# A change to a kernel

A Trainium2 kernel in Tile. Each change is traced through the code before it is run; then its result is given, and at the end why.

## The inputs

From the reference program:

~~~python
D_MODEL = 1024
BATCH = 1
SEQ = 512
DEPTH = 1
CHUNK = 64
Q_BLOCK = 128
HEAD_DIM = 64
N_HEADS_DSA = 8
N_HEADS_SB = 8
IDX_HEADS = 8
IDX_DIM = 64
TOPK_MAX = 256
N_REL_BUCKETS = 32
REL_MAX_DIST = 128
D_FF = 2816
CONV_WIDTH = 3
LN_EPS = 1e-5
DEEPNORM_ALPHA = (2.0 * DEPTH) ** 0.25
DEEPNORM_BETA = (8.0 * DEPTH) ** -0.25
WIDTH_DSA = N_HEADS_DSA * HEAD_DIM
WIDTH_SB = N_HEADS_SB * HEAD_DIM
IN_SIZES = (WIDTH_DSA, WIDTH_DSA, WIDTH_DSA, IDX_HEADS * IDX_DIM, IDX_DIM, IDX_HEADS,
            WIDTH_SB, WIDTH_SB, WIDTH_SB, D_MODEL, D_MODEL)
N_IN = sum(IN_SIZES)
IN_OFFSETS = tuple(int(o) for o in np.cumsum(IN_SIZES)[:-1])
kernel_name = 'hybrid_dsa_stickbreak_convffn_deepnorm'
_drawn_inputs = setup_inputs
def setup_inputs(seed: int = 0) -> dict:
    key = jax.random.key(seed)
    ks = jax.random.split(key, 16)
    f32 = jnp.float32
    nrm = lambda k, shape, scale: jax.random.normal(k, shape, f32) * scale
    return {
        'x': nrm(ks[0], (BATCH, SEQ, D_MODEL), 1.0),
        'rel_bias': nrm(ks[1], (N_REL_BUCKETS, N_HEADS_DSA), 0.5),
        'w_in': nrm(ks[2], (DEPTH, D_MODEL, N_IN), D_MODEL ** -0.5),
        'b_gates': nrm(ks[3], (DEPTH, 2, D_MODEL), 0.02),
        'w_branch_dsa': nrm(ks[4], (DEPTH, WIDTH_DSA, D_MODEL), WIDTH_DSA ** -0.5),
        'w_branch_sb': nrm(ks[5], (DEPTH, WIDTH_SB, D_MODEL), WIDTH_SB ** -0.5),
        'w_out': nrm(ks[6], (DEPTH, D_MODEL, D_MODEL), DEEPNORM_BETA * D_MODEL ** -0.5),
        'ln1_g': 1.0 + nrm(ks[7], (DEPTH, D_MODEL), 0.02),
        'ln1_b': nrm(ks[8], (DEPTH, D_MODEL), 0.02),
        'w_ffn_in': nrm(ks[9], (DEPTH, D_MODEL, 2 * D_FF), D_MODEL ** -0.5),
        'conv_w': nrm(ks[10], (DEPTH, CONV_WIDTH, D_FF), CONV_WIDTH ** -0.5),
        'conv_b': nrm(ks[11], (DEPTH, D_FF), 0.02),
        'w_ffn_out': nrm(ks[12], (DEPTH, D_FF, D_MODEL), DEEPNORM_BETA * D_FF ** -0.5),
        'ln2_g': 1.0 + nrm(ks[13], (DEPTH, D_MODEL), 0.02),
        'ln2_b': nrm(ks[14], (DEPTH, D_MODEL), 0.02),
    }
def setup_inputs(seed=0):
    import zlib
    import numpy as np
    out = dict(_drawn_inputs(seed))
    spreads = {}
    factors = {'rel_bias': 2.856,
     'b_gates': 33.916,
     'ln1_g': 2.73,
     'ln1_b': 2.835,
     'conv_b': 8.0,
     'ln2_g': 7.491,
     'ln2_b': 7.867}
    for name, (base, spread) in spreads.items():
        noise = np.random.default_rng([zlib.crc32(name.encode()), seed]).standard_normal(out[name].shape)
        drawn = base * np.exp(spread * noise) if base else spread * noise
        out[name] = __import__('jax').numpy.asarray(drawn.astype(out[name].dtype))
    for name, factor in factors.items():
        out[name] = (out[name] * factor).astype(out[name].dtype)
    return out
~~~

## The kernel

This version passes the check below.

~~~python
import math
from contextlib import ExitStack
import numpy as np
import concourse.bass as bass
import concourse.tile as tile
from concourse import mybir
from concourse.masks import make_identity
from concourse._compat import with_exitstack
F32 = mybir.dt.float32
F32R = mybir.dt.float32r
AF = mybir.ActivationFunctionType
ALU = mybir.AluOpType
PSUM = bass.MemoryType.PSUM
S = 512
D = 1024
DFF = 2816
H = 8
NB = 4
KC = D // 128
FC = DFF // 128
NREL = 640
ALPHA = 2.0 ** 0.25
EPS = 1e-5
NSEL = 128
BIG = 1.0e30
INVALID = -3.0e38
TAKEN = -3.3e38
FILL = ("vs qs0 ks0 qs1 ks1 qs2 ks2 gb0 gb1 qs3 ks3 gb2 gb3 qa0 ka0 gb4 qa1 ka1 va gb5 bs0 bs1 qa2 ka2 gb6 gb7 bs2 bs3 "
        "qa3 ka3 ga0 ga1 ga2 ga3 ga4 ga5").split()
GAP = 15
EARLY = 4
TKEYS = [t for t in FILL if t[:-1] in ("qs", "ks", "qa", "ka", "gb", "ga")]
TKEYS += [f"ga{n}" for n in range(8) if f"ga{n}" not in TKEYS]
POOL_LO = [t for t in FILL if t[:-1] in ("qs", "ks", "gb")] + ["qa0", "ka0"]
POOL_LO += [f"va{g}" for g in range(4)] + [f"d1b_{i}" for i in (0, 1, 2, 7)]
OFF = {0: 0, 2: 128, 3: 512, 1: 1024}
ATT = 1280
def r32(ap):
    return ap.bitcast(F32)
class Stream:
    def __init__(self, nc, raw, ring, pieces, ahead_load, ahead_split, place=None, lo_on_pool=()):
        self.nc, self.raw, self.ring, self.pieces = nc, raw, ring, pieces
        self.place = {} if place is None else place
        self.lo_on_pool = set(lo_on_pool)
        self.al, self.asp = ahead_load, ahead_split
        self.loaded, self.split, self.used = {}, {}, 0
        self.nl = self.ns = 0
    def _advance(self, upto):
        nc = self.nc
        n = len(self.pieces)
        while self.nl < min(n, upto + self.al):
            key, src = self.pieces[self.nl]
            w = src.shape[-1]
            t = self.raw.tile([128, 1024], F32, tag="raw", name=f"raw_{self.nl}")
            nc.sync.dma_start(t[:, :w], src)
            self.loaded[self.nl] = (t, w)
            self.nl += 1
        while self.ns < min(n, upto + self.asp, self.nl):
            t, w = self.loaded.pop(self.ns)
            key = self.pieces[self.ns][0]
            if key in self.place:
                hi, lo = self.place[key](key)
            else:
                hi = self.ring.tile([128, 1024], F32R, tag="whi", name=f"whi_{self.ns}")
                lo = self.ring.tile([128, 1024], F32R, tag="wlo", name=f"wlo_{self.ns}")
            nc.scalar.activation(hi[:, :w], t[:, :w], AF.Copy)
            eng = nc.gpsimd if key in self.lo_on_pool else nc.vector
            eng.tensor_sub(lo[:, :w], t[:, :w], r32(hi[:, :w]))
            self.split[self.ns] = (hi, lo)
            self.ns += 1
    def get(self, key):
        i = self.used
        assert self.pieces[i][0] == key, (self.pieces[i][0], key)
        self._advance(i + 1)
        self.used += 1
        return self.split.pop(i)
@with_exitstack
def tile_block(ctx: ExitStack, tc: tile.TileContext, xT, xN, w_qi, w_ki, w_t, w_v, w_br, w_o, w_fi, w_fo,
               bg, cw, rel, onehot, lnp, out):
    nc = tc.nc
    def close(p):
        p.__exit__(None, None, None)
    def open_pool(name, side=None, **kw):
        c = tc.tile_pool(name=name, bufs=1, side=side, **kw)
        return c, c.__enter__()
    cst = ctx.enter_context(tc.tile_pool(name="cst", bufs=1))
    rawp = ctx.enter_context(tc.tile_pool(name="rawp", bufs=3))
    ring = ctx.enter_context(tc.tile_pool(name="ring", bufs=3))
    psA = ctx.enter_context(tc.tile_pool(name="psA", bufs=4, space=PSUM))
    psB = ctx.enter_context(tc.tile_pool(name="psB", bufs=4, space=PSUM))
    xc, xp = open_pool("xp", side="right")
    bc, bp = open_pool("bp")
    def pa(name):
        return psA.tile([128, 512], F32, tag="A", name=name)
    def pb(name):
        return psB.tile([128, 512], F32, tag="B", name=name)
    order = [(f"qi{k}", w_qi[k]) for k in range(KC)]
    def pieces(t):
        if t == "ki":
            return [(t, w_ki)]
        if t in ("vs", "va"):
            return [(f"{t}{g}", w_v[t == "va", g]) for g in range(4)]
        if t[:-1] in ("bs", "ba"):
            return [(t, w_br[t[:-1] == "bs", int(t[-1])])]
        return [(t, w_t[TKEYS.index(t)])] if t in TKEYS else []
    for t in ["ki"] + FILL:
        order += pieces(t)
    for p in range(4):
        order += pieces(f"ba{p}")
        for n in (2 * p, 2 * p + 1):
            if f"ga{n}" not in FILL:
                order += pieces(f"ga{n}")
    order += [(f"wo{k}", w_o[k]) for k in range(KC)]
    for f in range(FC):
        order.append((f"u{f}", w_fi[2 * f]))
        order.append((f"g{f}", w_fi[2 * f + 1]))
        if f >= 1 and f % 2 == 1:
            order.append((f"d0_{f//2}", w_fo[0, f // 2]))
    order += [(f"d1a_{i}", w_fo[1, i]) for i in range(FC // 2)]
    again = (0, 1, 2, 7)
    order += [(f"d1b_{i}", w_fo[1, i]) for i in again]
    place = {}
    st = Stream(nc, rawp, ring, order, 3, 3, place, POOL_LO)
    ident = cst.tile([128, 128], F32, name="ident")
    make_identity(nc, ident)
    first = bp.tile([128, 512], F32, name="first")
    nc.gpsimd.memset(first, 0.0)
    nc.gpsimd.affine_select(first, first, pattern=[[1, 512]], compare_op=ALU.not_equal, fill=1.0,
                            base=-383, channel_multiplier=-1)
    mhalf = cst.tile([128, 1], F32, name="mhalf")
    nc.gpsimd.memset(mhalf, -0.5)
    nc.scalar.activation(mhalf, mhalf, AF.Sigmoid)
    nc.gpsimd.memset(mhalf, -0.5)
    bgt = cst.tile([128, 16], F32, name="bgt")
    cwt = cst.tile([128, FC, 4], F32, name="cwt")
    xh, xl = [], []
    qps = [pa(f"qi_ps{n}") for n in range(4)]
    for k in range(KC):
        xr = bp.tile([128, 512], F32, tag="k", bufs=4, name=f"xr{k}")
        nc.sync.dma_start(xr, xT[k * 128:(k + 1) * 128, :])
        h = xp.tile([128, 512], F32R, tag="xh", bufs=KC, name=f"xh{k}")
        l = xp.tile([128, 512], F32R, tag="xl", bufs=KC, name=f"xl{k}")
        nc.scalar.activation(h, xr, AF.Copy)
        nc.vector.tensor_sub(l, xr, r32(h))
        xh.append(h)
        xl.append(l)
        wh, wl = st.get(f"qi{k}")
        for n in range(4):
            c = slice(n * 128, n * 128 + 128)
            nc.tensor.matmul(qps[n], wh[:, c], h, start=(k == 0), stop=False)
            nc.tensor.matmul(qps[n], wh[:, c], l, start=False, stop=False)
            nc.tensor.matmul(qps[n], wl[:, c], h, start=False, stop=(k == KC - 1))
    nc.gpsimd.dma_start(bgt, bg)
    nc.gpsimd.dma_start(cwt.rearrange("p a b -> p (a b)"), cw)
    oh = bp.tile([32, NREL], F32, tag="beta", bufs=2, name="oh")
    rb = cst.tile([32, H], F32, name="rb")
    nc.gpsimd.dma_start(oh, onehot)
    nc.gpsimd.dma_start(rb, rel)
    line = bp.tile([H, NREL], F32, tag="beta", bufs=2, name="line")
    for a, b in ((0, 512), (512, NREL)):
        ps = pb("line_ps")
        nc.tensor.matmul(ps[:H, :b - a], rb, oh[:, a:b], start=True, stop=True)
        nc.scalar.activation(line[:, a:b], ps[:H, :b - a], AF.Copy, scale=-1.0)
    s_line = nc.dram_tensor("s_line", (H, NREL), F32, kind="Internal").ap()
    s_win = nc.dram_tensor("s_win", (H, 128, 512), F32, kind="Internal").ap()
    nc.gpsimd.dma_start(s_line, line)
    nc.gpsimd.dma_start(s_win, bass.AP(tensor=s_line.tensor, offset=s_line.offset + 127,
                                       ap=[[NREL, H], [-1, 128], [1, 512]]))
    def proj_t(key, M=128):
        wh, wl = st.get(key)
        ps = pa(f"{key}_ps")
        for k in range(KC):
            c = slice(k * M, k * M + M)
            nc.tensor.matmul(ps[:M], wh[:, c], xh[k], start=(k == 0), stop=False)
            nc.tensor.matmul(ps[:M], wh[:, c], xl[k], start=False, stop=False)
            nc.tensor.matmul(ps[:M], wl[:, c], xh[k], start=False, stop=(k == KC - 1))
            yield 3
        return ps
    def whole(gen):
        try:
            while True:
                next(gen)
        except StopIteration as e:
            return e.value
    def stack_hl(ps, tag, bufs, name):
        a = bp.tile([128, 512], F32R, tag=tag, bufs=bufs, name=f"{name}a")
        b = bp.tile([128, 512], F32R, tag=tag, bufs=bufs, name=f"{name}b")
        nc.scalar.activation(a[0:64], ps[0:64], AF.Copy)
        nc.scalar.activation(b[64:128], ps[64:128], AF.Copy)
        nc.vector.tensor_sub(a[64:128], ps[0:64], r32(a[0:64]))
        nc.vector.tensor_sub(b[0:64], ps[64:128], r32(b[64:128]))
        return a, b
    def stack_dup(ps, scale, name):
        a = bp.tile([128, 2, 512], F32R, tag="q", bufs=4, name=f"{name}a")
        b = bp.tile([128, 2, 512], F32R, tag="q", bufs=4, name=f"{name}b")
        for t, own, oth in ((a, slice(0, 64), slice(64, 128)), (b, slice(64, 128), slice(0, 64))):
            nc.scalar.activation(t[own, 0], ps[own], AF.Copy, scale=scale)
            nc.vector.scalar_tensor_tensor(t[own, 1], ps[own], scale, r32(t[own, 0]), op0=ALU.mult, op1=ALU.subtract)
            nc.scalar.dma_start(r32(t[oth]), r32(t[own]))
        return a, b
    def proj_v(which, name):
        pss = [pa(f"{name}_ps{i}") for i in range(NB)]
        for g in range(4):
            wh, wl = st.get(f"{which}{g}")
            for kk in range(2):
                k = 2 * g + kk
                c = slice(kk * 512, kk * 512 + 512)
                for i in range(NB):
                    r = slice(i * 128, i * 128 + 128)
                    nc.tensor.matmul(pss[i], xh[k][:, r], wh[:, c], start=(k == 0), stop=False)
                    nc.tensor.matmul(pss[i], xh[k][:, r], wl[:, c], start=False, stop=False)
                    nc.tensor.matmul(pss[i], xl[k][:, r], wh[:, c], start=False, stop=(k == KC - 1))
                    yield 3
        vt = []
        for i in range(NB):
            v = bp.tile([128, H, 2, 64], F32R, tag="v", bufs=4, name=f"{name}{i}")
            src = pss[i].rearrange("p (h d) -> p h d", h=H)
            nc.scalar.activation(v[:, :, 0, :], src, AF.Copy)
            nc.vector.tensor_sub(v[:, :, 1, :], src, r32(v[:, :, 0, :]))
            vt.append(v)
        return vt
    qi, index = [], {}
    def idx_queries():
        for n in range(4):
            a = xp.tile([128, 512], F32R, tag="m", bufs=8, name=f"qi{n}a")
            b = xp.tile([128, 512], F32R, tag="m", bufs=8, name=f"qi{n}b")
            ps = qps[n]
            nc.scalar.activation(a[0:64], ps[0:64], AF.Copy)
            nc.scalar.activation(b[64:128], ps[64:128], AF.Copy)
            nc.vector.tensor_sub(a[64:128], ps[0:64], r32(a[0:64]))
            nc.vector.tensor_sub(b[0:64], ps[64:128], r32(b[64:128]))
            qi.extend((a, b))
    def idx_keys():
        ps = whole(proj_t("ki", M=72))
        kih = bp.tile([128, 512], F32R, tag="pt", bufs=8, name="kih")
        kil = bp.tile([128, 512], F32R, tag="pt", bufs=8, name="kil")
        wiT = bp.tile([8, 512], F32, tag="pt", bufs=8, name="wiT")
        nc.scalar.activation(wiT, ps[64:72], AF.Copy, scale=float(H) ** -0.5)
        for r in (slice(0, 64), slice(64, 128)):
            nc.scalar.activation(kih[r], ps[0:64], AF.Copy)
            nc.vector.tensor_sub(kil[r], ps[0:64], r32(kih[0:64]))
        wi = cst.tile([128, 3, H], F32, name="wi")
        ps = pb("wi_ps")
        for j in (1, 2, 3):
            nc.tensor.transpose(ps[:, (j - 1) * H:j * H], wiT[:, j * 128:j * 128 + 128], ident[:H, :H])
        nc.vector.tensor_copy(wi.rearrange("p a b -> p (a b)"), ps[:, :3 * H])
        index["k"] = kih, kil, wi
    score = {j: bp.tile([128, 128 * (j + 1)], F32, name=f"score{j}") for j in (1, 2, 3)}
    def idx_scores():
        kih, kil, wi = index["k"]
        for h in range(H):
            yield 0
            for j in (1, 2, 3):
                N = 128 * (j + 1)
                ps = pb("dot_ps")
                r = slice(j * 128, j * 128 + 128)
                nc.tensor.matmul(ps[:, :N], qi[h][:, r], kih[:, :N], start=True, stop=False)
                nc.tensor.matmul(ps[:, :N], qi[h][:, r], kil[:, :N], start=False, stop=True)
                rl = bp.tile([128, 512], F32, tag="pt", bufs=8, name="relu")
                nc.scalar.activation(rl[:, :N], ps[:, :N], AF.Relu, scale=0.125)
                w = wi[:, j - 1, h:h + 1]
                if h == 0:
                    nc.vector.tensor_scalar(score[j], rl[:, :N], w, None, op0=ALU.mult)
                else:
                    nc.vector.scalar_tensor_tensor(score[j], rl[:, :N], w, score[j], op0=ALU.mult, op1=ALU.add)
    def select(j):
        N = 128 * (j + 1)
        sc = score[j]
        nc.gpsimd.memset(sc[0:64, N - 64:N], INVALID)
        for _ in range(NSEL // 8):
            m8 = bp.tile([128, 8], F32, tag="m8", bufs=2, name="m8")
            nc.vector.max(m8, sc)
            nc.vector.match_replace(sc, m8, sc, TAKEN)
            yield
        nc.vector.tensor_scalar(sc, sc, TAKEN, BIG, op0=ALU.not_equal, op1=ALU.mult)
    rounds = (None for j in (1, 2, 3) for _ in select(j))
    def select_some(n):
        for _ in zip(range(n), rounds):
            pass
    def turn_weights(a):
        groups = (((0, 0),), ((1, 0), (3, 384)), ((2, 0),))
        pth, ptl = {}, {}
        for grp in groups:
            ps = pb("tr_ps")
            width = 0
            for i, o in grp:
                for j in range(i, NB):
                    c = OFF[j] + i * 128
                    nc.tensor.transpose(ps[:, o + (j - i) * 128:o + (j - i) * 128 + 128], a[:, c:c + 128], ident)
                width = max(width, o + 512 - 128 * i)
            th = bp.tile([128, 512], F32R, tag="pt", bufs=8, name="pth")
            tl = bp.tile([128, 512], F32R, tag="pt", bufs=8, name="ptl")
            nc.scalar.activation(th[:, :width], ps[:, :width], AF.Copy)
            nc.vector.tensor_sub(tl[:, :width], ps[:, :width], r32(th[:, :width]))
            for i, o in grp:
                pth[i] = th[:, o:o + 512 - 128 * i]
                ptl[i] = tl[:, o:o + 512 - 128 * i]
        return pth, ptl
    def weigh(pth, ptl, vt, h, ytmp):
        ps = pb("av_ps")
        seq = [(i, t) for i in range(NB) for t in (pth, ptl)]
        for n, (i, t) in enumerate(seq):
            nc.tensor.matmul(ps[:, 128 * i:512], vt[i][:, h].rearrange("p a d -> p (a d)"), t[i],
                             start=(n == 0), stop=(n == len(seq) - 1))
        own = slice(64 * (h % 2), 64 * (h % 2) + 64)
        oth = slice(64 - 64 * (h % 2), 128 - 64 * (h % 2))
        tmp = bp.tile([128, 512], F32, tag="av", bufs=2, name="avt")
        nc.scalar.activation(tmp[own], ps[oth], AF.Copy)
        nc.vector.tensor_add(ytmp[own], ps[own], tmp[own])
    def finish_pair(ytmp, name):
        yh = xp.tile([128, 512], F32R, tag="y", bufs=12, name=f"{name}h")
        yl = xp.tile([128, 512], F32R, tag="y", bufs=12, name=f"{name}l")
        nc.scalar.activation(yh, ytmp, AF.Copy)
        nc.vector.tensor_sub(yl, ytmp, r32(yh))
        return yh, yl
    def sb_head(q, k, h):
        beta = bp.tile([128, ATT], F32, tag="beta", bufs=2, name="beta")
        keep = bp.tile([128, ATT + 1], F32, tag="keep", bufs=2, name="keep")
        nc.gpsimd.memset(keep[:, ATT:ATT + 1], 0.0)
        for grp in ((3,), (0, 2), (1,)):
            ps = pb("z_ps")
            o = 0
            for j in grp:
                N = 128 * (j + 1)
                for hl in range(2):
                    nc.tensor.matmul(ps[:, o:o + N], q[:, hl, j * 128:j * 128 + 128], k[:, :N],
                                     start=(hl == 0), stop=(hl == 1))
                o += N
            c = slice(OFF[grp[0]], OFF[grp[0]] + o)
            nc.scalar.activation(keep[:, c], ps[:, :o], AF.Sigmoid, scale=-0.125)
            nc.scalar.activation(beta[:, c], ps[:, :o], AF.Sigmoid, scale=0.125)
        for j in (0, 2, 3, 1):
            N = 128 * (j + 1)
            lo, hi = OFF[j], OFF[j] + N
            rev = keep[:, hi:lo:-1]
            nc.vector.tensor_tensor_scan(rev, rev, first[:, 512 - N:512][:, ::-1], 0.0, op0=ALU.mult, op1=ALU.max)
        nc.vector.tensor_mul(beta, beta, keep[:, 1:ATT + 1])
        return beta
    def dsa_head(q, k, h):
        win = bp.tile([128, 512], F32, tag="win", bufs=2, name="win")
        nc.sync.dma_start(win, s_win[h])
        nc.gpsimd.memset(win[0:64, 448:512], BIG)
        bm = bp.tile([128, ATT + 1], F32, tag="keep", bufs=2, name="bm")
        for j in (1, 2, 3):
            N = 128 * (j + 1)
            nc.gpsimd.tensor_add(bm[:, OFF[j]:OFF[j] + N], win[:, 512 - N:512], score[j])
        lg = bp.tile([128, ATT], F32, tag="beta", bufs=2, name="lg")
        mn = bp.tile([128, NB], F32, tag="mn", bufs=2, name="mn")
        sm = bp.tile([128, NB], F32, tag="sm", bufs=2, name="sm")
        rs = bp.tile([128, NB], F32, tag="rs", bufs=2, name="rs")
        for grp in ((3,), (0, 2), (1,)):
            ps = pb("l_ps")
            o = 0
            for j in grp:
                N = 128 * (j + 1)
                for hl in range(2):
                    nc.tensor.matmul(ps[:, o:o + N], q[:, hl, j * 128:j * 128 + 128], k[:, :N],
                                     start=(hl == 0), stop=(hl == 1))
                c = slice(OFF[j], OFF[j] + N)
                b = win[:, 384:512] if j == 0 else bm[:, c]
                nc.vector.tensor_tensor_reduce(out=lg[:, c], in0=ps[:, o:o + N], in1=b, scale=1.0, scalar=3.0e38,
                                               op0=ALU.add, op1=ALU.min, accum_out=mn[:, j:j + 1])
                nc.scalar.activation(lg[:, c], lg[:, c], AF.Exp, scale=-1.0, bias=mn[:, j:j + 1],
                                     accum_out=sm[:, j:j + 1])
                o += N
        nc.vector.reciprocal(rs, sm)
        for j in range(NB):
            c = slice(OFF[j], OFF[j] + 128 * (j + 1))
            nc.vector.tensor_scalar(lg[:, c], lg[:, c], rs[:, j:j + 1], None, op0=ALU.mult)
        return lg
    def branch(br, key, ys, p, use):
        wh, wl = st.get(f"{key}{p}")
        for nn in range(2):
            ps = pa(f"{key}_ps")
            for k in range(4):
                c = slice(nn * 512 + k * 128, nn * 512 + k * 128 + 128)
                nc.tensor.matmul(ps, wh[:, c], ys[k][0], start=(k == 0), stop=False)
                nc.tensor.matmul(ps, wh[:, c], ys[k][1], start=False, stop=False)
                nc.tensor.matmul(ps, wl[:, c], ys[k][0], start=False, stop=(k == 3))
                yield 3
            use(2 * p + nn, ps)
    def use_s(n, ps):
        nc.vector.tensor_mul(m[n], ps, m[n])
    qk, vals, ys, ya, m, early, gps, done = {}, {}, [], [], [], {}, {}, set()
    def filler(t):
        kind, n = (t[:-1], int(t[-1])) if t[-1].isdigit() else (t, 0)
        if kind in ("vs", "va"):
            vals[kind[1]] = yield from proj_v(kind, kind)
        elif kind == "bs":
            yield from branch(1, "bs", ys, n, use_s)
        else:
            ps = yield from proj_t(t)
            if kind in ("qs", "qa"):
                qk[t] = stack_dup(ps, 1.0 if kind == "qs" else -0.125, t)
            elif kind in ("ks", "ka"):
                qk[t] = stack_hl(ps, "k", 4, t)
            elif kind == "gb":
                g = xp.tile([128, 512], F32, tag="m", bufs=8, name=t)
                nc.scalar.activation(g, ps, AF.Sigmoid, bias=bgt[:, 8 + n:9 + n])
                m.append(g)
            elif n >= EARLY:
                gps[n] = ps
            else:
                g = xp.tile([128, 512], F32, tag="y", bufs=12, name=t)
                nc.scalar.activation(g, ps, AF.Identity, bias=bgt[:, n:n + 1])
                early[n] = g
        done.add(t)
    fillers = (c for t in FILL for c in filler(t))
    def fill(n):
        while n > 0:
            c = next(fillers, None)
            if c is None:
                return
            n -= c
    def fill_until(*keys):
        while not all(k in done for k in keys):
            fill(1)
    idx_queries()
    idx_keys()
    for _ in idx_scores():
        fill(9)
    heads = [("s", h) for h in range(H)] + [("a", h) for h in range(H)]
    def start_head(i):
        w, h = heads[i]
        fill_until(f"q{w}{h//2}", f"k{w}{h//2}")
        if i == H:
            select_some(99)
        return (sb_head if w == "s" else dsa_head)(qk[f"q{w}{h//2}"][h % 2], qk[f"k{w}{h//2}"][h % 2], h)
    weights = start_head(0)
    fill_until("qs1", "ks1")
    for i, (w, h) in enumerate(heads):
        following = start_head(i + 1) if i + 1 < len(heads) else None
        select_some(2)
        fill(GAP)
        pth, ptl = turn_weights(weights)
        select_some(2)
        fill(GAP)
        if h % 2 == 0:
            ytmp = bp.tile([128, 512], F32, tag="yt", bufs=2, name=f"y{w}t{h//2}")
        fill_until(f"v{w}")
        weigh(pth, ptl, vals[w], h, ytmp)
        if h % 2 == 1:
            (ys if w == "s" else ya).append(finish_pair(ytmp, f"y{w}{h//2}"))
        select_some(2)
        fill(GAP)
        weights = following
    fill(9999)
    close(bc)
    cc, cp = open_pool("cp", reuse_waits="tile")
    def place_wo(key):
        return (cp.tile([128, 1024], F32R, tag="woh", bufs=8, name=f"{key}h"),
                cp.tile([128, 1024], F32R, tag="wol", bufs=8, name=f"{key}l"))
    for k in range(KC):
        place[f"wo{k}"] = place_wo
    mh = [None] * 8
    ml = [None] * 8
    def use_a(n, ps):
        if n in early:
            ga = early[n]
            nc.scalar.activation(ga, ga, AF.Sigmoid)
        else:
            ga = cp.tile([128, 512], F32, tag="ga", bufs=1, name=f"ga{n}")
            nc.scalar.activation(ga, gps[n], AF.Sigmoid, bias=bgt[:, n:n + 1])
        nc.vector.tensor_mul(ga, ps, ga)
        nc.vector.tensor_add(ga, ga, m[n])
        mh[n] = cp.tile([128, 512], F32R, tag="mh", bufs=8, name=f"mh{n}")
        ml[n] = cp.tile([128, 512], F32R, tag="ml", bufs=8, name=f"ml{n}")
        nc.scalar.activation(mh[n], ga, AF.Copy)
        nc.vector.tensor_sub(ml[n], ga, r32(mh[n]))
    for p in range(4):
        wh_wl = st.get(f"ba{p}")
        for n in (2 * p, 2 * p + 1):
            if n not in early and n not in gps:
                gps[n] = whole(proj_t(f"ga{n}"))
            ps = pb("ba_ps")
            wh, wl = wh_wl
            for k in range(4):
                c = slice((n % 2) * 512 + k * 128, (n % 2) * 512 + k * 128 + 128)
                nc.tensor.matmul(ps, wh[:, c], ya[k][0], start=(k == 0), stop=False)
                nc.tensor.matmul(ps, wh[:, c], ya[k][1], start=False, stop=False)
                nc.tensor.matmul(ps, wl[:, c], ya[k][0], start=False, stop=(k == 3))
            use_a(n, ps)
    close(xc)
    dc, dp = open_pool("dp", side="right", reuse_waits="tile")
    def bcast(row, tag):
        t = dp.tile([128, D], F32, tag=tag, name=f"ln{row}")
        nc.gpsimd.dma_start(t, bass.AP(tensor=lnp.tensor, offset=lnp.offset + row * D, ap=[[0, 128], [1, D]]))
        return t
    def norm_stats(r, parts):
        mv = dp.tile([128, 2], F32, tag="mv", bufs=2, name="mv")
        nc.vector.bn_aggr(mv, parts)
        rstd = dp.tile([128, 1], F32, tag="rstd", bufs=2, name="rstd")
        nc.vector.tensor_scalar(rstd, mv[:, 1:2], EPS, None, op0=ALU.add)
        nc.gpsimd.tensor_tensor(rstd, rstd, mhalf, op=ALU.pow)
        return mv, rstd
    def norm_apply(dst, r, mv, rstd, g, b, c):
        nc.vector.scalar_tensor_tensor(dst[:, c], r[:, c], mv[:, 0:1], g[:, c], op0=ALU.subtract, op1=ALU.mult)
        nc.vector.scalar_tensor_tensor(dst[:, c], dst[:, c], rstd, b[:, c], op0=ALU.mult, op1=ALU.add)
    g1, b1 = bcast(0, "lg"), bcast(1, "lb")
    wo = [st.get(f"wo{k}") for k in range(KC)]
    x1 = [dp.tile([128, D], F32, tag="r", bufs=NB, name=f"r{j}") for j in range(NB)]
    for j in range(NB):
        nc.sync.dma_start(x1[j], xN[j * 128:(j + 1) * 128, :])
    qc, qp = open_pool("qp", side="right", reuse_waits="tile")
    x1h = qp.tile([128, KC, S], F32R, name="x1h")
    x1l = qp.tile([128, KC, S], F32R, name="x1l")
    def out_proj(j):
        t0 = slice(j * 128, j * 128 + 128)
        pss = []
        for nh in range(2):
            c = slice(nh * 512, nh * 512 + 512)
            ps = pb("o_ps")
            for k in range(KC):
                nc.tensor.matmul(ps, mh[k][:, t0], wo[k][0][:, c], start=(k == 0), stop=False)
                nc.tensor.matmul(ps, mh[k][:, t0], wo[k][1][:, c], start=False, stop=False)
                nc.tensor.matmul(ps, ml[k][:, t0], wo[k][0][:, c], start=False, stop=(k == KC - 1))
            pss.append(ps)
        return pss
    def first_norm(j, pss):
        r = x1[j]
        parts = dp.tile([128, 2, 6], F32, tag="parts", bufs=2, name="parts")
        for nh in range(2):
            c = slice(nh * 512, nh * 512 + 512)
            nc.vector.scalar_tensor_tensor(r[:, c], r[:, c], ALPHA, pss[nh], op0=ALU.mult, op1=ALU.add)
            nc.vector.bn_stats(parts[:, nh], r[:, c])
        mv, rstd = norm_stats(r, parts)
        for nh in range(2):
            norm_apply(r, r, mv, rstd, g1, b1, slice(nh * 512, nh * 512 + 512))
    def turn(j):
        t0 = slice(j * 128, j * 128 + 128)
        for nh in range(2):
            ps = pb("xt_ps")
            for k in range(4):
                kk = nh * 4 + k
                nc.tensor.transpose(ps[:, k * 128:k * 128 + 128], x1[j][:, kk * 128:kk * 128 + 128], ident)
            src = ps.rearrange("p (k t) -> p k t", k=4)
            nc.scalar.activation(x1h[:, nh * 4:nh * 4 + 4, t0], src, AF.Copy)
            nc.vector.tensor_sub(x1l[:, nh * 4:nh * 4 + 4, t0], src, r32(x1h[:, nh * 4:nh * 4 + 4, t0]))
    for j in range(NB):
        first_norm(j, out_proj(j))
        if j >= 1:
            turn(j - 1)
    close(cc)
    ec, ep = open_pool("ep", reuse_waits="tile")
    g2, b2 = bcast(2, "lg"), bcast(3, "lb")
    def ffn_in(w, ps, c):
        wh, wl = w
        for k in range(KC):
            kc = slice(k * 128, k * 128 + 128)
            nc.tensor.matmul(ps[:, c], wh[:, kc], x1h[:, k, c], start=(k == 0), stop=False)
            nc.tensor.matmul(ps[:, c], wh[:, kc], x1l[:, k, c], start=False, stop=False)
            nc.tensor.matmul(ps[:, c], wl[:, kc], x1h[:, k, c], start=False, stop=(k == KC - 1))
    hh, hl = [], []
    def activate(f, ups, gps_):
        u = ep.tile([128, S + 2], F32, tag="u", bufs=2, name="u")
        nc.gpsimd.memset(u[:, 0:2], 0.0)
        nc.scalar.activation(u[:, 2:S + 2], ups, AF.Copy)
        c = ep.tile([128, S], F32, tag="c", bufs=2, name="c")
        nc.vector.tensor_scalar(c, u[:, 0:S], cwt[:, f, 0:1], None, op0=ALU.mult)
        nc.vector.scalar_tensor_tensor(c, u[:, 1:S + 1], cwt[:, f, 1:2], c, op0=ALU.mult, op1=ALU.add)
        nc.vector.scalar_tensor_tensor(c, u[:, 2:S + 2], cwt[:, f, 2:3], c, op0=ALU.mult, op1=ALU.add)
        nc.scalar.activation(c, c, AF.Gelu_apprx_tanh, bias=cwt[:, f, 3:4])
        nc.vector.tensor_mul(c, gps_, c)
        a = ep.tile([128, S], F32R, tag="hh", bufs=FC, name=f"hh{f}")
        b = ep.tile([128, S], F32R, tag="hl", bufs=FC, name=f"hl{f}")
        nc.scalar.activation(a, c, AF.Copy)
        nc.vector.tensor_sub(b, c, r32(a))
        hh.append(a)
        hl.append(b)
    def ffn_out(f, w, pss, blocks, start, stop):
        wh, wl = w
        c = slice((f % 2) * 512, (f % 2) * 512 + 512)
        for j in blocks:
            r = slice(j * 128, j * 128 + 128)
            nc.tensor.matmul(pss[j], hh[f][:, r], wh[:, c], start=start, stop=False)
            nc.tensor.matmul(pss[j], hh[f][:, r], wl[:, c], start=False, stop=False)
            nc.tensor.matmul(pss[j], hl[f][:, r], wh[:, c], start=False, stop=stop)
    full, t_lo, t_hi = slice(0, S), slice(0, 256), slice(256, 512)
    w0 = [st.get("u0"), st.get("g0"), st.get("u1")]
    ps0 = [pa("u_ps"), pa("g_ps"), pa("u_ps")]
    for w, ps in zip(w0, ps0):
        ffn_in(w, ps, t_lo)
    turn(NB - 1)
    for w, ps in zip(w0, ps0):
        ffn_in(w, ps, t_hi)
    p0 = {}
    for f in range(FC):
        if f == 0:
            ups, gps_ = ps0[0], ps0[1]
        else:
            if f == 1:
                ups = ps0[2]
            else:
                ups = pa("u_ps")
                ffn_in(st.get(f"u{f}"), ups, full)
            gps_ = pa("g_ps")
            ffn_in(st.get(f"g{f}"), gps_, full)
        activate(f, ups, gps_)
        if f % 2 == 1:
            if f == 1:
                p0 = {j: pb(f"d0_ps{j}") for j in range(NB)}
            wd = st.get(f"d0_{f//2}")
            ffn_out(f - 1, wd, p0, range(NB), f == 1, False)
            ffn_out(f, wd, p0, range(NB), False, f == FC - 1)
    close(qc)
    wc, wp = open_pool("wp", side="right", reuse_waits="tile")
    def place_d1(key):
        return (wp.tile([128, 1024], F32R, tag="dh", bufs=4, name=f"{key}h"),
                wp.tile([128, 1024], F32R, tag="dl", bufs=4, name=f"{key}l"))
    for i in (3, 4, 5, 6):
        place[f"d1a_{i}"] = place_d1
    parts2 = []
    for j in range(NB):
        pt = dp.tile([128, 2, 6], F32, tag="parts2", bufs=NB, name="parts2")
        nc.vector.scalar_tensor_tensor(x1[j][:, 0:512], x1[j][:, 0:512], ALPHA, p0[j], op0=ALU.mult, op1=ALU.add)
        nc.vector.bn_stats(pt[:, 0], x1[j][:, 0:512])
        parts2.append(pt)
    def finish(j, ps):
        r = x1[j]
        nc.vector.scalar_tensor_tensor(r[:, 512:1024], r[:, 512:1024], ALPHA, ps, op0=ALU.mult, op1=ALU.add)
        nc.vector.bn_stats(parts2[j][:, 1], r[:, 512:1024])
        mv, rstd = norm_stats(r, parts2[j])
        for nh in range(2):
            c = slice(nh * 512, nh * 512 + 512)
            norm_apply(r, r, mv, rstd, g2, b2, c)
            nc.sync.dma_start(out[j * 128:(j + 1) * 128, c], r[:, c])
    p1 = {j: pa(f"d1_ps{j}") for j in range(3)}
    kept = {}
    for i in range(FC // 2):
        kept[i] = st.get(f"d1a_{i}")
        ffn_out(2 * i, kept[i], p1, range(3), i == 0, False)
        ffn_out(2 * i + 1, kept[i], p1, range(3), False, i == FC // 2 - 1)
    p1[3] = pa("d1_ps3")
    last = (10, 9, 8, 3, 4, 5, 6) + again
    for n, i in enumerate(last):
        wd = st.get(f"d1b_{i}") if i in again else kept[i]
        ffn_out(2 * i, wd, p1, (3,), n == 0, False)
        ffn_out(2 * i + 1, wd, p1, (3,), False, n == len(last) - 1)
    for j in range(NB):
        finish(j, p1[j])
    close(wc)
    close(ec)
    close(dc)
def _buckets():
    starts = [0, 1, 2, 3, 4, 5, 6, 7, 8, 12, 16, 23, 32, 46, 64, 91]
    m = np.zeros((32, NREL), np.float32)
    for u in range(NREL):
        rel = u - (S - 1)
        b = max(i for i, s in enumerate(starts) if s <= abs(rel))
        m[b + (16 if rel > 0 else 0), u] = 1.0
    return m
def _layout(inp):
    c = np.ascontiguousarray
    def chunk(w, a, n=128):
        return w[:, a:a + n].reshape(-1, 128, n).transpose(1, 0, 2).reshape(128, -1)
    x, w_in = inp["x"][0], inp["w_in"][0]
    o = np.cumsum([0, 512, 512, 512, 512, 64, 8, 512, 512, 512, 1024, 1024])
    qa, ka, va, qi, ki, _, qs, ks, vs, ga, gb = (int(v) for v in o[:11])
    base = {"qs": qs, "ks": ks, "qa": qa, "ka": ka, "gb": gb, "ga": ga}
    w_v = [w_in[:, a:a + 512].reshape(4, 2, 128, 512).transpose(0, 2, 1, 3).reshape(4, 128, 1024) for a in (vs, va)]
    w_br = []
    for w in (inp["w_branch_dsa"][0], inp["w_branch_sb"][0]):
        w_br.append(w.reshape(4, 128, 4, 2, 128).transpose(2, 1, 3, 0, 4).reshape(4, 128, 1024))
    fi = inp["w_ffn_in"][0]
    w_fi = [chunk(fi, (f // 2) * 128 + (f % 2) * DFF) for f in range(2 * FC)]
    w_fo = inp["w_ffn_out"][0].reshape(FC // 2, 2, 128, 2, 512).transpose(3, 0, 2, 1, 4).reshape(2, FC // 2, 128, 1024)
    cw = np.concatenate([inp["conv_w"][0], inp["conv_b"]], 0)
    return [
        ("xT", c(x.T)),
        ("xN", c(x)),
        ("w_qi", c(w_in[:, qi:qi + 512].reshape(KC, 128, 512))),
        ("w_ki", c(chunk(w_in, ki, 72))),
        ("w_t", c(np.stack([chunk(w_in, base[t[:-1]] + 128 * int(t[-1])) for t in TKEYS]))),
        ("w_v", c(np.stack([np.stack(list(w)) for w in (w_v[0], w_v[1])]))),
        ("w_br", c(np.stack(w_br))),
        ("w_o", c(inp["w_out"][0].reshape(KC, 128, 1024))),
        ("w_fi", c(np.stack(w_fi))),
        ("w_fo", c(w_fo)),
        ("bg", c(inp["b_gates"][0].reshape(16, 128).T)),
        ("cw", c(cw.reshape(4, FC, 128).transpose(2, 1, 0).reshape(128, 4 * FC))),
        ("rel", c(inp["rel_bias"])),
        ("onehot", _buckets()),
        ("lnp", c(np.stack([inp["ln1_g"][0], inp["ln1_b"][0], inp["ln2_g"][0], inp["ln2_b"][0]]))),
    ]
def kernel(**inputs):
    import concourse.bacc as _bacc
    import concourse.tile as _tile
    from concourse import mybir as _mybir
    from concourse.bass_utils import run_bass_kernel_spmd as _run
    nc = _bacc.Bacc("TRN2", target_bir_lowering=False, num_devices=1)
    arrays, args = {}, []
    for name, a in _layout({k: np.asarray(v) for k, v in inputs.items()}):
        arrays[f"in_{name}_dram"] = a
        args.append(nc.dram_tensor(f"in_{name}_dram", a.shape, _mybir.dt.from_np(a.dtype), kind="ExternalInput").ap())
    args.append(nc.dram_tensor("out_0_dram", (S, D), F32, kind="ExternalOutput").ap())
    with _tile.TileContext(nc, schedule_with_timeline_sim=True) as tc:
        tile_block(tc, *args)
    r = _run(nc, [arrays], core_ids=[0])
    return r.results[0]["out_0_dram"].reshape(1, S, D)
~~~

## The check

Each version is built for the chip and then run in the instruction-level simulator with its race detector on. The run must end, and the outputs must be finite and agree with the reference within bounds. A version can fail by a data race, a semaphore race, a deadlock, NaN or inf, wrong values, a read of memory that it has not written, or a refusal by the build. The simulator fills memory that was never written with NaN and refuses most reads of bytes that still belong to an earlier tile. Tile gives a tile its slot at its first write; tiles of one tag take their slots in the order in which the code first writes them, while other ready work may be reordered; a deadlock over slots is found when the kernel is built.

## Change 1, to the kernel above

~~~diff
--- before.py
+++ after.py
@@ -28,11 +28,13 @@
 FILL = ("vs qs0 ks0 qs1 ks1 qs2 ks2 gb0 gb1 qs3 ks3 gb2 gb3 qa0 ka0 gb4 qa1 ka1 va gb5 bs0 bs1 qa2 ka2 gb6 gb7 bs2 bs3 "
         "qa3 ka3 ga0 ga1 ga2 ga3 ga4 ga5").split()
 GAP = 15
+WARM = 9
 EARLY = 4
+HELD = 5
 TKEYS = [t for t in FILL if t[:-1] in ("qs", "ks", "qa", "ka", "gb", "ga")]
 TKEYS += [f"ga{n}" for n in range(8) if f"ga{n}" not in TKEYS]
 POOL_LO = [t for t in FILL if t[:-1] in ("qs", "ks", "gb")] + ["qa0", "ka0"]
-POOL_LO += [f"va{g}" for g in range(4)] + [f"d1b_{i}" for i in (0, 1, 2, 7)]
+POOL_LO += [f"va{g}" for g in range(4)]
 OFF = {0: 0, 2: 128, 3: 512, 1: 1024}
 ATT = 1280
 def r32(ap):
@@ -116,11 +118,14 @@
         order.append((f"g{f}", w_fi[2 * f + 1]))
         if f >= 1 and f % 2 == 1:
             order.append((f"d0_{f//2}", w_fo[0, f // 2]))
-    order += [(f"d1a_{i}", w_fo[1, i]) for i in range(FC // 2)]
-    again = (0, 1, 2, 7)
-    order += [(f"d1b_{i}", w_fo[1, i]) for i in again]
+    order += [(f"d1_{i}", w_fo[1, i]) for i in range(FC // 2)]
     place = {}
     st = Stream(nc, rawp, ring, order, 3, 3, place, POOL_LO)
+    idle = bp.tile([128, 512], mybir.dt.bfloat16, tag="beta", bufs=2, name="idle")
+    nc.vector.memset(idle, 0.0)
+    ps = pb("idle_ps")
+    for _ in range(WARM):
+        nc.tensor.matmul(ps, idle[:, :128], idle, start=True, stop=True)
     ident = cst.tile([128, 128], F32, name="ident")
     make_identity(nc, ident)
     first = bp.tile([128, 512], F32, name="first")
@@ -567,14 +572,15 @@
         nc.vector.tensor_sub(b, c, r32(a))
         hh.append(a)
         hl.append(b)
-    def ffn_out(f, w, pss, blocks, start, stop):
+    def ffn_out(f, w, pss, blocks, start, stop, part=slice(0, 512)):
         wh, wl = w
-        c = slice((f % 2) * 512, (f % 2) * 512 + 512)
+        c = slice((f % 2) * 512 + part.start, (f % 2) * 512 + part.stop)
         for j in blocks:
             r = slice(j * 128, j * 128 + 128)
-            nc.tensor.matmul(pss[j], hh[f][:, r], wh[:, c], start=start, stop=False)
-            nc.tensor.matmul(pss[j], hh[f][:, r], wl[:, c], start=False, stop=False)
-            nc.tensor.matmul(pss[j], hl[f][:, r], wh[:, c], start=False, stop=stop)
+            ps = pss[j][:, :part.stop - part.start]
+            nc.tensor.matmul(ps, hh[f][:, r], wh[:, c], start=start, stop=False)
+            nc.tensor.matmul(ps, hh[f][:, r], wl[:, c], start=False, stop=False)
+            nc.tensor.matmul(ps, hl[f][:, r], wh[:, c], start=False, stop=stop)
     full, t_lo, t_hi = slice(0, S), slice(0, 256), slice(256, 512)
     w0 = [st.get("u0"), st.get("g0"), st.get("u1")]
     ps0 = [pa("u_ps"), pa("g_ps"), pa("u_ps")]
@@ -605,39 +611,50 @@
     close(qc)
     wc, wp = open_pool("wp", side="right", reuse_waits="tile")
     def place_d1(key):
-        return (wp.tile([128, 1024], F32R, tag="dh", bufs=4, name=f"{key}h"),
-                wp.tile([128, 1024], F32R, tag="dl", bufs=4, name=f"{key}l"))
-    for i in (3, 4, 5, 6):
-        place[f"d1a_{i}"] = place_d1
+        return (wp.tile([128, 1024], F32R, tag="dh", bufs=HELD - 3, name=f"{key}h"),
+                wp.tile([128, 1024], F32R, tag="dl", bufs=HELD - 3, name=f"{key}l"))
+    for i in range(FC // 2 - HELD, FC // 2 - 3):
+        place[f"d1_{i}"] = place_d1
     parts2 = []
+    def add_mix(j, n, ps, c):
+        nc.vector.scalar_tensor_tensor(x1[j][:, c], x1[j][:, c], ALPHA, ps, op0=ALU.mult, op1=ALU.add)
+        nc.vector.bn_stats(parts2[j][:, n], x1[j][:, c])
     for j in range(NB):
-        pt = dp.tile([128, 2, 6], F32, tag="parts2", bufs=NB, name="parts2")
-        nc.vector.scalar_tensor_tensor(x1[j][:, 0:512], x1[j][:, 0:512], ALPHA, p0[j], op0=ALU.mult, op1=ALU.add)
-        nc.vector.bn_stats(pt[:, 0], x1[j][:, 0:512])
-        parts2.append(pt)
-    def finish(j, ps):
+        parts2.append(dp.tile([128, 3 if j == 3 else 2, 6], F32, name=f"parts2_{j}"))
+        add_mix(j, 0, p0[j], slice(0, 512))
+    def finish(j):
         r = x1[j]
-        nc.vector.scalar_tensor_tensor(r[:, 512:1024], r[:, 512:1024], ALPHA, ps, op0=ALU.mult, op1=ALU.add)
-        nc.vector.bn_stats(parts2[j][:, 1], r[:, 512:1024])
         mv, rstd = norm_stats(r, parts2[j])
-        for nh in range(2):
-            c = slice(nh * 512, nh * 512 + 512)
+        for c in (slice(0, 512), slice(512, 1024)):
             norm_apply(r, r, mv, rstd, g2, b2, c)
-            nc.sync.dma_start(out[j * 128:(j + 1) * 128, c], r[:, c])
+            nc.scalar.dma_start(out[j * 128:(j + 1) * 128, c], r[:, c])
     p1 = {j: pa(f"d1_ps{j}") for j in range(3)}
-    kept = {}
+    lo_c, hi_c = slice(0, 256), slice(256, 512)
+    p3 = [pa("d1_ps3"), pb("d1_ps3")]
+    def last_block(i, d, c, n):
+        ffn_out(2 * i, d, {3: p3[n]}, (3,), i == 0, False, c)
+        ffn_out(2 * i + 1, d, {3: p3[n]}, (3,), False, i == FC // 2 - 1, c)
+    held = []
     for i in range(FC // 2):
-        kept[i] = st.get(f"d1a_{i}")
-        ffn_out(2 * i, kept[i], p1, range(3), i == 0, False)
-        ffn_out(2 * i + 1, kept[i], p1, range(3), False, i == FC // 2 - 1)
-    p1[3] = pa("d1_ps3")
-    last = (10, 9, 8, 3, 4, 5, 6) + again
-    for n, i in enumerate(last):
-        wd = st.get(f"d1b_{i}") if i in again else kept[i]
-        ffn_out(2 * i, wd, p1, (3,), n == 0, False)
-        ffn_out(2 * i + 1, wd, p1, (3,), False, n == len(last) - 1)
-    for j in range(NB):
-        finish(j, p1[j])
+        d = st.get(f"d1_{i}")
+        if i >= FC // 2 - HELD:
+            held.append((i, d))
+            continue
+        ffn_out(2 * i, d, p1, range(3), i == 0, False)
+        ffn_out(2 * i + 1, d, p1, range(3), False, False)
+        last_block(i, d, lo_c, 0)
+        last_block(i, d, hi_c, 1)
+    for j in range(3):
+        for i, d in held:
+            ffn_out(2 * i, d, p1, (j,), False, False)
+            ffn_out(2 * i + 1, d, p1, (j,), False, i == FC // 2 - 1)
+        add_mix(j, 1, p1[j], slice(512, 1024))
+        finish(j)
+    for n, c in enumerate((lo_c, hi_c)):
+        for i, d in held:
+            last_block(i, d, c, n)
+        add_mix(3, 1 + n, p3[n][:, :256], slice(512 + c.start, 512 + c.stop))
+    finish(3)
     close(wc)
     close(ec)
     close(dc)
~~~

### Trace

1. The diff, hunk by hunk.
- Constants: `WARM = 9`, `HELD = 5`; `d1b_*` leaves `POOL_LO`.
- `order`: `d1a_*` and `d1b_*` become eleven pieces `d1_0..d1_10`. New bf16 tile `idle` (tag "beta", bufs=2), a VectorE memset, nine matmuls into `idle_ps` (tag B).
- `ffn_out`: new `part` narrows the weight columns and the PSUM output.
- Tail: tags "dh"/"dl" get bufs 2, placed for `range(6, 8)`; `parts2` gets one tile per block, three records for j=3; the output DMA moves to `nc.scalar`; `p3` is one A bank and one B bank; the loops are reordered around `held`.

2. Warm-up. The memset writes all of `idle` before the matmuls read it. The shapes are lhsT [128,128] and rhs [128,512] bf16, output fp32 [128,512], one bank. Every matmul has `start=True`. `idle_ps` is never read, so its last accessor is the ninth matmul, and later B tiles open with `start=True` or a transpose. Can tag "beta" jam? The writes are `idle`, `oh`, `line`, with two slots. `line` takes the slot of `idle`, whose release depends only on the memset and TensorE. `oh` is read by the `line_ps` matmuls into psB, which has three more banks. The first `beta` waits for `oh` or `line` as before. No cycle forms, and the tag size stays that of `lg` (5120 B).

3. Ring slots (bufs=3 for "whi" and "wlo"). `get` of piece i calls `_advance(i+1)`, which splits up to piece i+3 in program order.
- `held` is i = 6..10. Pieces 6 and 7 go to `wp` (2 slots, 2 tiles). Pieces 8, 9, 10 need the three ring slots together.
- `d1_8` is written in `get("d1_5")` and needs a slot of `d1_3..5` released. `d1_3` is consumed in trip 3, which needs nothing from `d1_8`.
- `d1_9` and `d1_10` take the slots of `d1_4` and `d1_5`, both consumed inside their own trips before `held` begins.
- Nothing follows `d1_10` in `order`, so no further ring tile is asked for. Five held pieces occupy 2 + 3 slots.
- Is `place` set in time? `get("d0_10")` splits up to `d1_2`; `d1_6` is split in `get("d1_3")`, after `place[f"d1_{i}"] = place_d1`.
- `wp` shrinks from 32 KiB to 16 KiB per partition.

4. PSUM slots. `p1[0..2]` and `p3[0]` fill tag A's four banks; the last `u_ps`/`g_ps` are released by `activate(21, ...)`. `p3[1]` needs a B bank while `p0[0..3]` hold all four. `add_mix(j, 0, p0[j], ...)` reads `p0[j]` on VectorE, depends only on the finished `d0` groups, and is traced before the `d1` loop. That read frees the bank. Each of the five accumulators has its own bank, so no `first_mm` clears another group's bits.

5. Accumulation flags. For `p1[j]`: `start` at i=0, f=0; f=0..11 in the first loop; f=12..21 in the `held` loop; `stop` at i=10 on f=21. For `p3[n]`: `start` at `i == 0`, trips 0..5 in the first loop, 6..10 in the last, `stop` on f=21. All 22 values of f arrive once in each group.

6. Columns. `w_fo[1, i]` holds two f-rows of output columns 512..1023. For odd f with `hi_c`, `c = slice(512+256, 512+512)`, which is output columns 768..1023, written to `p3[1][:, :256]`. `add_mix(3, 2, p3[1][:, :256], slice(768, 1024))` matches. For `lo_c`, output columns 512..767 match `slice(512, 768)`. Columns 256..511 of both banks are never read. Each element of `x1[j]` is scaled by `ALPHA` exactly once.

7. `parts2` allocation. The call has no `tag`; the names are `parts2_0..3` and `dp` has bufs=1. The call sits inside `append(...)`, so the explicit name is the only label, and the passing `score{j}` tiles, all live together in a bufs=1 pool, show distinct names giving distinct slots. All records are written before `finish(j)`: indices 0, 1 for j<3; 0, 1, 2 for j=3.

8. Output DMA on `nc.scalar`. It is an fp32 to fp32 copy with no cast, legal on a hardware queue. It reads `r[:, c]` after `norm_apply`, a tracked dependency. The ScalarE splits of `d1_8..10` do not depend on it, and its producers need those splits first. No wait closes a loop.

9. Statistics of block 3. `bn_stats` now runs on 512, 256 and 256 columns, and `nc.vector.bn_aggr(mv, parts)` merges the three records. In the passing code every merge has two records of 512. Does the merge weight each record by its element count? A record has six values, room for counts, but whether `bn_aggr` uses them for both mean and variance the Trainium skill does not say.
- Weighted case: mean and variance equal those over 1024 columns, and block 3 is right.
- Equal-weight case: the mean is (mA+mB+mC)/3 instead of mA/2+mB/4+mC/4, an error of mA/6 − mB/12 − mC/12.
- Size of that error: `ln1_g` is near 2.73 and `ALPHA` is 1.19, so the part of r that is `ALPHA` times the old `x1[j]` has a spread near 3.3, and the FFN output adds to it; let σ be the spread of r. Each mean has noise σ/√512 = 0.044σ or σ/16 = 0.0625σ, giving √(0.0074² + 2·0.0052²)σ ≈ 0.010σ. The variance shifts by about 1.5 %, so rstd by about 0.7 %.
- With `ln2_g` near 7.5, rows 384..511 would be off by about 0.08 on values of spread 7.5, far above the precision this hi/lo kernel keeps.
- A merge that weights only the mean would still leave the variance error.
This step stays open on an instruction's semantics. The unequal split is the one place where the arithmetic of the statistics departs from the passing form.

10. Weighing. Slots, banks, flags, columns and first writes close in steps 2 to 8, so no race, deadlock, unwritten read or refusal follows from the printed lines. The remaining risk is step 9, a finite error in one quarter of the rows, and no printed line closes it either way. The counts carried per record favour a weighted merge, and each record already holds more than one partial statistic that the merge must combine. The forecast leans to a pass, with `bn_aggr` on `parts2[3]` as the riskiest new access and wrong values as the alternative.

Verdict before the run: it passes the check (chance of passing: 57 in 100).

### Result

The version passed the check.

## Why change 1 passed

A near version was refused by the build:

~~~text
ValueError: I-6425: Engine Pool is invalid for TensorScalarPtr instruction. Must be DVE. A scalar_tensor_tensor runs only on the Vector engine (DVE), and the compiler refuses the program. Use nc.vector.scalar_tensor_tensor
  line 716, in kernel: tile_block(tc, *args)
  line 659, in tile_block: finish(3)
  line 631, in finish: norm_apply(r, r, mv, rstd, g2, b2, c, eng)
  line 502, in norm_apply: eng.scalar_tensor_tensor(dst[:, c], r[:, c], mv[:, 0:1], g[:, c], op0=ALU.subtract, op1=ALU.mult)
~~~

From that version to this one:

~~~diff
--- before.py
+++ after.py
@@ -29,5 +29,5 @@
         "qa3 ka3 ga0 ga1 ga2 ga3 ga4 ga5").split()
 GAP = 15
-WARM = 0
+WARM = 9
 EARLY = 4
 HELD = 5
@@ -499,7 +499,7 @@
         nc.gpsimd.tensor_tensor(rstd, rstd, mhalf, op=ALU.pow)
         return mv, rstd
-    def norm_apply(dst, r, mv, rstd, g, b, c, eng=nc.vector):
-        eng.scalar_tensor_tensor(dst[:, c], r[:, c], mv[:, 0:1], g[:, c], op0=ALU.subtract, op1=ALU.mult)
-        eng.scalar_tensor_tensor(dst[:, c], dst[:, c], rstd, b[:, c], op0=ALU.mult, op1=ALU.add)
+    def norm_apply(dst, r, mv, rstd, g, b, c):
+        nc.vector.scalar_tensor_tensor(dst[:, c], r[:, c], mv[:, 0:1], g[:, c], op0=ALU.subtract, op1=ALU.mult)
+        nc.vector.scalar_tensor_tensor(dst[:, c], dst[:, c], rstd, b[:, c], op0=ALU.mult, op1=ALU.add)
     g1, b1 = bcast(0, "lg"), bcast(1, "lb")
     wo = [st.get(f"wo{k}") for k in range(KC)]
@@ -626,8 +626,6 @@
         r = x1[j]
         mv, rstd = norm_stats(r, parts2[j])
-        for a, b, eng in ((0, 512, nc.vector), (512, 1024, nc.vector)) if j < 3 else (
-                (0, 384, nc.vector), (768, 1024, nc.gpsimd), (384, 768, nc.vector)):
-            c = slice(a, b)
-            norm_apply(r, r, mv, rstd, g2, b2, c, eng)
+        for c in (slice(0, 512), slice(512, 1024)):
+            norm_apply(r, r, mv, rstd, g2, b2, c)
             nc.scalar.dma_start(out[j * 128:(j + 1) * 128, c], r[:, c])
     p1 = {j: pa(f"d1_ps{j}") for j in range(3)}
~~~

The edit most open to wrong values is block 3's second layer norm. Its statistics now come from three `bn_stats` records of 512, 256 and 256 columns, merged by `nc.vector.bn_aggr(mv, parts)`. The run agrees with the reference within bounds, so in the simulator this unequal merge is good enough; on the chip it is not run.

The slots close in the code. Held pieces `d1_6` and `d1_7` take the two "dh"/"dl" slots of `bufs=HELD - 3`, placed there by `range(FC // 2 - HELD, FC // 2 - 3)`. Pieces `d1_8` to `d1_10` take the three ring slots.

The near version shows a second hazard in the rewritten `finish`. It gave block 3's columns 768 to 1023 to Pool through `(768, 1024, nc.gpsimd)`, so `eng.scalar_tensor_tensor` was issued there, and the build refused I-6425 at `finish(3)`. The rule comes from the message: a `scalar_tensor_tensor` runs only on the Vector engine. This version loops `for c in (slice(0, 512), slice(512, 1024))` and `norm_apply` names `nc.vector` for both instructions, so neither reaches Pool. The passing kernel was protected in the same way, by `nc.vector` fixed in `norm_apply`.

The trace in hindsight. The forecast was right. Steps 3 to 6 carried it by closing ring slots, PSUM banks, flags and columns; step 10 chose the pass. Step 9 left open how `bn_aggr` weights records; step 10's lean to a weighted merge, from counts it took each record to carry, was a guess. The pass settles that doubt for the simulator, at least within the bounds; the chip is not run. Step 10's remark that each record holds several partial statistics was also a guess. Step 7 inferred separate slots from distinct names by analogy with `score{j}`, and the pass is consistent with this but does not prove it, since `finish(j)` needs no record of a later block and one shared slot would close no cycle either. The engine of `norm_apply` was not examined, since this change leaves it on `nc.vector`.

To carry over. When a kernel's tail is re-split and elementwise work is handed to another engine, check each instruction against that engine: the build accepts `scalar_tensor_tensor` only on VectorE. When `bn_stats` chunks become unequal, treat the `bn_aggr` merge as the value risk to test.
